# A change to a kernel

A Trainium2 kernel in raw Bass. Each change is traced through the code before it is run; then its result is given, and at the end why.

## The inputs

From the reference program:

~~~python
D_MODEL = 1024
BATCH = 1
SEQ = 512
DEPTH = 1
DEC_BATCH = 8
DEC_SEQ = 8
PAST_LEN = 2048
PAGE_SIZE = 128
HEAD_DIM = 64
MIX_WIDTH = D_MODEL
A_WIDTH = MIX_WIDTH // 2
B_WIDTH = MIX_WIDTH - A_WIDTH
A_HEADS = A_WIDTH // HEAD_DIM
B_HEADS = B_WIDTH // (2 * HEAD_DIM)
B_VDIM = 2 * HEAD_DIM
DILATIONS = ((128, 1), (512, 4), (2048, 16))
WINDOW_MAX = 2048
BAND_BLOCK = 128
D_FF = ((8 * D_MODEL // 3 + 127) // 128) * 128
ROPE_THETA = 10000.0
LN_EPS = 1e-5
RMS_EPS = 1e-5
DEEPNORM_ALPHA = (2.0 * DEPTH) ** 0.25
DEEPNORM_BETA = (8.0 * DEPTH) ** -0.25
FFN_RES = 0.5
N_ADA = 9
QKV_SPLITS = (A_WIDTH, 2 * A_WIDTH, 3 * A_WIDTH,
              3 * A_WIDTH + 2 * B_HEADS * HEAD_DIM,
              3 * A_WIDTH + 4 * B_HEADS * HEAD_DIM)
QKV_WIDTH = 3 * A_WIDTH + 4 * B_HEADS * HEAD_DIM + B_HEADS * B_VDIM
kernel_name = "hybrid_dilated_diff_attn_decoder_step"
_drawn_inputs = setup_inputs
def setup_inputs(seed: int = 0) -> dict:
    key = jax.random.key(seed)
    ks = jax.random.split(key, 24)
    f32 = jnp.float32
    n_pages = PAST_LEN // PAGE_SIZE
    n_pool = (DEC_BATCH * n_pages * 5) // 4
    w_buf = min(WINDOW_MAX, PAST_LEN)
    def nrm(k, shape, scale=1.0):
        return jax.random.normal(k, shape, f32) * scale
    perm = jax.random.permutation(ks[8], n_pool)
    page_table = perm[: DEC_BATCH * n_pages].reshape(DEC_BATCH, n_pages).astype(jnp.int32)
    return {
        "x_prompt": nrm(ks[0], (BATCH, SEQ, D_MODEL)),
        "x_sample": nrm(ks[1], (DEC_BATCH, DEC_SEQ, D_MODEL)),
        "c_prompt": nrm(ks[2], (BATCH, D_MODEL)),
        "c_sample": nrm(ks[3], (DEC_BATCH, D_MODEL)),
        "cache_win_k": nrm(ks[4], (DEPTH, DEC_BATCH, w_buf, A_HEADS, HEAD_DIM)),
        "cache_win_v": nrm(ks[5], (DEPTH, DEC_BATCH, w_buf, A_HEADS, HEAD_DIM)),
        "cache_diff_k": nrm(ks[6], (DEPTH, n_pool, PAGE_SIZE, B_HEADS, 2, HEAD_DIM)),
        "cache_diff_v": nrm(ks[7], (DEPTH, n_pool, PAGE_SIZE, B_HEADS, B_VDIM)),
        "page_table": page_table,
        "ln_g": 1.0 + nrm(ks[9], (DEPTH, 3, D_MODEL), 0.02),
        "ln_b": nrm(ks[10], (DEPTH, 3, D_MODEL), 0.02),
        "w_ada": nrm(ks[11], (DEPTH, D_MODEL, N_ADA * D_MODEL), D_MODEL ** -0.5),
        "b_ada": nrm(ks[12], (DEPTH, N_ADA * D_MODEL), 0.02),
        "ffn1_w_in": nrm(ks[13], (DEPTH, D_MODEL, 2 * D_FF), D_MODEL ** -0.5),
        "ffn1_w_out": nrm(ks[14], (DEPTH, D_FF, D_MODEL), DEEPNORM_BETA * D_FF ** -0.5),
        "ffn2_w_in": nrm(ks[15], (DEPTH, D_MODEL, 2 * D_FF), D_MODEL ** -0.5),
        "ffn2_w_out": nrm(ks[16], (DEPTH, D_FF, D_MODEL), DEEPNORM_BETA * D_FF ** -0.5),
        "w_qkv": nrm(ks[17], (DEPTH, D_MODEL, QKV_WIDTH), D_MODEL ** -0.5),
        "w_o": nrm(ks[18], (DEPTH, MIX_WIDTH, D_MODEL), DEEPNORM_BETA * MIX_WIDTH ** -0.5),
        "diff_lambda": nrm(ks[19], (DEPTH, 4, HEAD_DIM), 0.1),
        "subln_g": 1.0 + nrm(ks[20], (DEPTH, B_VDIM), 0.02),
    }
def setup_inputs(seed=0):
    import zlib
    import numpy as np
    out = dict(_drawn_inputs(seed))
    spreads = {}
    factors = {'diff_lambda': 3.619, 'subln_g': 29.619, 'cache_win_k': 3.828, 'cache_win_v': 3.541}
    for name, (base, spread) in spreads.items():
        noise = np.random.default_rng([zlib.crc32(name.encode()), seed]).standard_normal(out[name].shape)
        drawn = base * np.exp(spread * noise) if base else spread * noise
        out[name] = __import__('jax').numpy.asarray(drawn.astype(out[name].dtype))
    for name, factor in factors.items():
        out[name] = (out[name] * factor).astype(out[name].dtype)
    return out
~~~

## The kernel

This version passes the check below. Parts that the changes do not touch are left out, as marked.

~~~python
import math
from contextlib import ExitStack
import concourse.bass as bass
import numpy as np
from concourse import mybir
F32 = mybir.dt.float32
F32R = mybir.dt.float32r
I32 = mybir.dt.int32
ALU = mybir.AluOpType
ACT = mybir.ActivationFunctionType
AX_X = mybir.AxisListType.X
ds = bass.ds
P = 128
D = 1024
DB = D // P
NPR = 512
PT_ = NPR // P
NB = 8
NS = 8
# ... lines 20 to 25 stand in the diff
NC_ = 1 + NB
NM = 9
MODS_AHEAD = 2
MODS_WITHIN = NM - MODS_AHEAD
QW = 512
E = 64
# ... lines 32 to 40 left out
WCH = HB * P
# ... lines 42 to 80 left out
def build(nc, x_prompt, x_sample, c_prompt, c_sample, win_k, win_v, diff_k, diff_v, page_table, ln_g, ln_b,
# ... lines 82 to 84 left out
    with ExitStack() as ctx:
        sems = {}
        def sem(name):
            if name not in sems:
                sems[name] = ctx.enter_context(nc.semaphore(name))
            return sems[name]
        at = [nc.sbuf_base + (-nc.sbuf_base) % 64]
        def place(name, shape, dt=F32, offset=None):
            size = int(np.prod(shape[1:])) * 4
            where = at[0] if offset is None else offset
            if offset is None:
                at[0] += (size + 63) // 64 * 64
            assert where + size <= nc.sbuf_usable_end, name
            return nc.alloc_sbuf_tensor_at(name, shape, dt, offset=where), where + (size + 63) // 64 * 64
        ident, _ = place("ident", [P, P])
        one_d, _ = place("one_d", [P, P])
        one_v, _ = place("one_v", [P, P])
        modT, _ = place("modT", [P, NM, DB, NC_])
        colT, _ = place("colT", [P, 128])
# ... lines 104 to 109 stand in the diff
        w32, o = place("w32", [P, 2, WCH])
        wreg.append(o)
        whi, o = place("whi", [P, 2, WCH], F32R)
        wreg.append(o)
        wlo, treg = place("wlo", [P, 2, WCH], F32R)
        tmp, _ = place("tmp", [P, 4, T])
# ... lines 116 to 121 stand in the diff
        AHALF = DB // 2 * D * 4
        hslots, lslots = freg + FB * T * 4 - 2 * AHALF, fend - 2 * AHALF
        xtok, o = place("xtok", [P, PT_, D], offset=freg)
        cT, o = place("cT", [P, DB, 32], offset=o)
        assert o <= hslots
        wada = [place(f"wada{n}", [P, DB // 2, D], offset=(hslots, lslots)[n // 2] + n % 2 * AHALF)[0] for n in range(4)]
        xstok, o = place("xstok", [NSM, D], offset=freg + FB * T * 4)
        modrow, o = place("modrow", [P, 256], offset=max(o, freg + (FB + MODS_WITHIN) * T * 4))
        assert o <= lslots and freg + MODS_WITHIN * T * 4 <= freg + PT_ * D * 4
        ctok, o = place("ctok", [NC_, D], offset=hreg)
# ... lines 132 to 160 left out
        assert o <= hreg
        S = (S0, S1)
        PTp0, o = place("PTp0", [P, PT_, NPR], offset=wreg[0])
        VH0, o = place("VH0", [P, PT_, P], offset=o)
        assert o <= wreg[1]
        PP, o = place("PP", [P, 4, NPR], offset=wreg[1])
        QP, o = place("QP", [P, 2, 2, P], offset=o)
        assert o <= wreg[2]
# ... lines 169 to 174 stand in the diff
        ps = ctx.enter_context(nc.psum_tensor("ps", [P, 8, 512], F32))
        block = ctx.enter_context(nc.Block())
        def pairs(eng, n, body, tail=0, head=1):
            for s in range(2 * head):
                body(s, s % 2)
            with eng.Fori(head, n // 2 - tail) as i:
                body(2 * i, 0)
                body(2 * i + 1, 1)
            for s in range(n - 2 * tail, n):
                body(s, s % 2)
        class Weights:
            def __init__(self, name, chunks, width, before, run=0):
                self.chunks, self.width, self.before, self.base = chunks, width, before, run * chunks
                self.landed = [sem(f"{name}_landed{slot}") for slot in range(2)]
                self.hi, self.lo, self.used = sem(name + "_hi"), sem(name + "_lo"), sem(name + "_used")
# ... lines 190 to 195 left out
        def load_chunk(ph, c, slot, src, nk):
            if not (isinstance(c, int) and c < 2):
                nc.sync.wait_ge(ph.lo, ph.base + c - 1)
            elif ph.before:
                nc.sync.wait_ge(ph.before.lo, ph.before.base + ph.before.chunks - 1 + c)
            dst = w32[:, slot, 0:ph.width].rearrange("p (k n) -> p k n", k=nk)
            nc.sync.dma_start(dst, src).then_inc(ph.landed[slot], 16)
        def split_hi(ph, c, slot):
            n = c // 2 * 16 if isinstance(c, int) else (c - slot) * 8
            nc.scalar.wait_ge(ph.landed[slot], 8 * ph.base + n + 16)
            if not (isinstance(c, int) and c < 2):
                nc.scalar.wait_ge(ph.used, ph.base + c - 1)
            elif ph.before:
                nc.scalar.wait_ge(ph.before.used, ph.before.base + ph.before.chunks - 1 + c)
            w = ph.width
            nc.scalar.activation(whi[:, slot, 0:w], w32[:, slot, 0:w], ACT.Copy).then_inc(ph.hi, 1)
        def split_lo(ph, c, slot):
            nc.vector.wait_ge(ph.hi, ph.base + c + 1)
# ... lines 214 to 224 stand in the diff
                wl = wlo[:, slot, k * P:(k + 1) * P]
                for n, (w, x) in enumerate(((wh, xhi), (wh, xlo), (wl, xhi))):
                    for h in range(2):
                        m = pe.matmul(ps[:, banks + h, 0:TH], w, x[:, kk, h * TH:(h + 1) * TH],
                                      start=(kk == 0 and n == 0), stop=(kk == kall - 1 and n == 2))
            m.then_inc(ph.used, 1)
        def fuse_affine(st):
            eng = nc.gpsimd
            a, b = modT[:, 3 * st + 1, :, :], modT[:, 3 * st, :, :]
            wide = lambda c: colT[:, c + (st - 1) * DB:c + st * DB].unsqueeze(2).to_broadcast([P, DB, NC_])
            eng.tensor_tensor(fuse[:], a, wide(96), ALU.mult).then_inc(sem("fused"), 1)
            eng.wait_ge(sem("fused"), 3 * st - 2)
# ... lines 237 to 254 stand in the diff
                eng.scalar_tensor_tensor(out=tmp[:, d % 2, 0:NPR], in0=xT[:, d, 0:NPR], scalar=modT[:, 3 * st + 1, d, 0:1],
                                         in1=hhi[:, d, 0:NPR].bitcast(F32), op0=ALU.mult,
                                         op1=ALU.subtract).then_inc(sem("step_rest"), 1)
                if d == 3:
                    eng.wait_ge(sem("step_shi"), st + 1)
                    eng.tensor_tensor(hlo[:, :, NPR:T], tmp[:, 2, 0:DB * NSM].rearrange("p (d s) -> p d s", s=NSM),
                                      hhi[:, :, NPR:T].bitcast(F32), ALU.subtract).then_inc(sem("step_slo"), 1)
        def modulate_scalar(st):
            eng = nc.scalar
            def lower(d):
                eng.wait_ge(sem("step_rest"), st * DB + d + 1)
                eng.activation(hlo[:, d, 0:NPR], tmp[:, d % 2, 0:NPR], ACT.Identity, bias=modT[:, 3 * st, d, 0:1],
                               scale=1.0).then_inc(sem("step_hlo"), 1)
            if st == 0:
                eng.wait_ge(sem("mods"), 2)
            else:
                eng.wait_ge(sem("fused"), 3 * st)
            for d in range(DB):
                if st > 0:
                    eng.wait_ge(sem("step_nrm"), (st - 1) * DB + d + 1)
                else:
                    eng.wait_ge(sem("x_copied"), d + 1)
                eng.activation(hhi[:, d, 0:NPR], xT[:, d, 0:NPR], ACT.Identity, bias=modT[:, 3 * st, d, 0:1],
                               scale=modT[:, 3 * st + 1, d, 0:1]).then_inc(sem("step_hhi"), 1)
# ... lines 279 to 281 left out
                    eng.wait_ge(sem("step_sh"), 2 * st + 2)
# ... lines 283 to 285 left out
        def modulate_pool(st):
# ... lines 287 to 289 left out
                eng.wait_ge(sem("mods"), 2)
            else:
                eng.wait_ge(sem("step_snrm"), st)
            hs = tmp[:, 2, 0:DB * NSM].rearrange("p (d b s) -> p d b s", b=NB, s=NS)
            xs = xT[:, :, NPR:T].rearrange("p d (b s) -> p d b s", s=NS)
            wide = lambda i: modT[:, i, :, 1:NC_].unsqueeze(3).to_broadcast([P, DB, NB, NS])
            eng.tensor_tensor(hs, xs, wide(3 * st + 1), ALU.mult).then_inc(sem("step_sh"), 1)
            eng.wait_ge(sem("step_sh"), 2 * st + 1)
            eng.tensor_tensor(hs, hs, wide(3 * st), ALU.add).then_inc(sem("step_sh"), 1)
            eng.wait_ge(sem("step_sh"), 2 * st + 2)
            eng.wait_ge(sem("step_rest"), st * DB + DB)
            for d in range(DB):
# ... lines 302 to 340 stand in the diff
                                         op0=ALU.mult, op1=ALU.add)
                eng.scalar_tensor_tensor(out=xT[:, d, TH:NPR], in0=ps[:, b + 1, 0:NPR - TH], scalar=gate,
                                         in1=xT[:, d, TH:NPR], op0=ALU.mult, op1=ALU.add)
                if d >= 1:
                    eng.wait_ge(sem("step_res"), st * DB + d)
                gs = tmp[:, 2, 0:NSM].rearrange("p (b s) -> p b s", s=NS)
                eng.tensor_tensor(gs, ps[:, b + 1, NPR - TH:TH].rearrange("p (b s) -> p b s", s=NS),
                                  modT[:, i_gate, d, 1:NC_].unsqueeze(2).to_broadcast([P, NB, NS]),
                                  ALU.mult).then_inc(sem("step_gs"), 1)
                eng.wait_ge(sem("step_gs"), st * DB + d + 1)
                eng.tensor_tensor(xT[:, d, NPR:T], xT[:, d, NPR:T], tmp[:, 2, 0:NSM],
                                  ALU.add).then_inc(sem("step_res"), 1)
                if n_half == 2 and 2 * d + 3 < n:
# ... lines 354 to 413 stand in the diff
        def ffn_in_scalar(st, ffn, ph):
            eng = nc.scalar
            def body(j, par):
                last = isinstance(j, int) and j == FB - 1
                if not last:
                    split_hi(ph, 2 * j + 2, 0)
                eng.wait_ge(ph.used, ph.base + 2 * j + 1)
                if not (isinstance(j, int) and j < 2):
                    eng.wait_ge(sem("ffn_mul"), ffn * FB + j - 1)
                eng.activation(tmp[:, par, :].rearrange("p (h t) -> p h t", h=2), ps[:, 0:2, 0:TH],
                               ACT.Silu).then_inc(sem("ffn_silu"), 1)
                if not last:
                    split_hi(ph, 2 * j + 3, 1)
                if ffn == 0 and isinstance(j, int) and j < MODS_WITHIN:
                    ada_row(MODS_AHEAD + j)
                eng.wait_ge(sem("ffn_mul"), ffn * FB + j + 1)
                eng.activation(ffhi[:, ds(j, 1), :].rearrange("p a t -> p (a t)"), tmp[:, 2 + par, :],
                               ACT.Copy).then_inc(sem("ffn_ffhi"), 1)
            pairs(eng, FB, body, tail=1, head=ADA_PAIRS if ffn == 0 else 1)
        def ffn_in_vector(st, ffn, ph):
            eng = nc.vector
            def body(j, par):
                last = isinstance(j, int) and j == FB - 1
                if not last:
                    split_lo(ph, 2 * j + 2, 0)
                eng.wait_ge(ph.used, ph.base + 2 * j + 2)
                eng.wait_ge(sem("ffn_silu"), ffn * FB + j + 1)
                if not (isinstance(j, int) and j < 2):
                    eng.wait_ge(sem("ffn_fflo"), ffn * FB + j - 1)
                half = lambda ap: ap.rearrange("p (h t) -> p h t", h=2)
                eng.tensor_tensor(half(tmp[:, 2 + par, :]), half(tmp[:, par, :]), ps[:, 2:4, 0:TH],
                                  ALU.mult).then_inc(sem("ffn_mul"), 1)
                if ffn == 0 and isinstance(j, int) and 1 <= j <= MODS_WITHIN:
                    ada_vector(MODS_AHEAD + j - 1)
                if not last:
                    split_lo(ph, 2 * j + 3, 1)
                eng.wait_ge(sem("ffn_ffhi"), ffn * FB + j + 1)
                eng.tensor_tensor(fflo[:, ds(j, 1), :].rearrange("p a t -> p (a t)"), tmp[:, 2 + par, :],
                                  ffhi[:, ds(j, 1), :].rearrange("p a t -> p (a t)").bitcast(F32),
                                  ALU.subtract).then_inc(sem("ffn_fflo"), 1)
            pairs(eng, FB, body, tail=1, head=ADA_PAIRS if ffn == 0 else 1)
        def ffn_loads(ffn, ph_in, ph_out, w_in, w_out):
# ... lines 456 to 458 left out
            def body(j, par):
                for gu in range(2):
                    load_chunk(ph_in, 2 * j + gu, gu, wi[:, :, ds(j * P + gu * FF, P)], DB)
                    if ffn == 0 and isinstance(j, int) and 1 <= j < NM - MODS_AHEAD - 1:
                        ada_load(2 * (j + MODS_AHEAD + 1) + gu)
                if ffn == 0 and isinstance(j, int) and j == 0:
                    for n in range(4):
                        ada_load(2 * MODS_AHEAD + n)
# ... lines 467 to 478 left out
        def ada_products(i, kh):
            pe = nc.tensor
            if kh == 0 and i >= 2:
                pe.wait_ge(sem("mod_row"), i - 1)
            n = 2 * i + kh
            pe.wait_ge(sem(f"ada_landed{n % 4}"), 16 * (n // 4 + 1))
            for k in range(4 * kh, 4 * kh + 4):
                for j in range(4):
                    m = pe.matmul(ps[32 * j:32 * j + 32, 4 + i % 2, 0:256], cT[:, k, :],
                                  wada[n % 4][:, k % 4, j * 256:(j + 1) * 256], start=(k == 0), stop=(k == DB - 1),
                                  tile_position=(0, 32 * j))
            m.then_inc(sem("ada_used"), 1)
# ... lines 491 to 504 left out
        def ada_vector(i):
# ... lines 506 to 510 left out
            eng.tensor_tensor(dst, src, b, ALU.add).then_inc(sem("mod_bias"), 1)
            eng.wait_ge(sem("mod_bias"), i + 1)
            a, m = {0: (0.0, 1.0), 1: (1.0, 1.0), 2: (0.0, (0.5, 1.0, 0.5)[i // 3])}[i % 3]
            eng.tensor_scalar(modT[:, i, :, :], modT[:, i, :, :], a, m, ALU.add, ALU.mult).then_inc(sem("mods"), 1)
        def start_sync():
# ... lines 516 to 523 left out
            eng.dma_start(lamb[:].rearrange("p a b -> p (a b)"),
                          diff_lambda.rearrange("l a e -> l (a e)").to_broadcast([P, 4 * E])).then_inc(sem("lam_landed"), 16)
            eng.dma_start(pages[:], page_table.rearrange("b n -> (b n)").unsqueeze(0)).then_inc(sem("pages"), 16)
            eng.dma_start(xtok[:], x_prompt.rearrange("b (t p) d -> p (b t) d", p=P)).then_inc(sem("x_landed"), 16)
            eng.dma_start(xstok[:], x_sample.rearrange("b s d -> (b s) d")).then_inc(sem("x_landed"), 16)
            for n in range(2 * MODS_AHEAD):
                ada_load(n)
        def start_pool():
            eng = nc.gpsimd
            eng.memset(cT[:], 0.0).then_inc(sem("pool_set"), 1)
# ... lines 534 to 539 stand in the diff
            pe.wait_ge(sem("csil"), 1)
            for k in range(DB):
                m = pe.transpose(ps[:, 0, k * 16:k * 16 + NC_], csil[:, k * P:(k + 1) * P], ident[0:NC_, 0:NC_])
            m.then_inc(sem("c_turned"), 1)
            pe.wait_ge(sem("rows_landed"), 64)
            pe.transpose(ps[:, 7, 0:121], rows[0:121, :], ident[0:121, 0:121]).then_inc(sem("rows_turned"), 1)
            pe.wait_ge(sem("x_landed"), 32)
            for k in range(DB):
                m = pe.transpose(ps[:, 3, k * NSM:(k + 1) * NSM], xstok[:, k * P:(k + 1) * P], ident[0:NSM, 0:NSM])
# ... lines 549 to 563 left out
        def start_scalar():
# ... lines 565 to 567 left out
            eng.wait_ge(sem("pool_set"), 1)
# ... lines 569 to 572 left out
            eng.activation(stat[:, 0:2], stat[:, 0:2], ACT.Exp).then_inc(sem("lam_exp"), 1)
            for k in range(DB):
                eng.wait_ge(sem("x_turned"), k + 1)
                eng.activation(xT[:, k, 0:NPR], ps[:, k % 3, :], ACT.Copy).then_inc(sem("x_copied"), 1)
            for i in range(MODS_AHEAD):
                ada_row(i)
        def start_vector():
# ... lines 580 to 582 left out
            eng.tensor_tensor(lamp[:], l4[:, :, 0, :], l4[:, :, 1, :], ALU.mult).then_inc(sem("lam_mul"), 1)
            eng.wait_ge(sem("lam_mul"), 1)
            eng.reduce_sum(stat[:, 0:2], lamp[:], AX_X).then_inc(sem("lam_dots"), 1)
# ... lines 586 to 589 left out
            eng.tensor_copy(xT[:, :, NPR:T], ps[:, 3, :].rearrange("p (k s) -> p k s", s=NSM)).then_inc(sem("xs_copied"), 1)
            eng.wait_ge(sem("lam_exp"), 1)
            eng.tensor_tensor(stat[:, 2:3], stat[:, 1:2], stat[:, 0:1], ALU.subtract).then_inc(sem("lam_sub"), 1)
            eng.wait_ge(sem("lam_sub"), 1)
            eng.tensor_scalar(stat[:, 3:4], stat[:, 2:3], -LAM_INIT, None, ALU.add).then_inc(sem("lam"), 1)
# ... lines 595 to 597 left out
            eng.wait_ge(sem("mods"), MODS_AHEAD)
            eng.wait_ge(sem("xs_copied"), 1)
        ROTS = (0, 1, 3, 4)
        VS = (2, 5)
# ... lines 602 to 605 left out
        def qkv_sync():
# ... lines 607 to 614 left out
            def store(g):
                op, os_ = (flat(a) for a in outs[g])
                ready = "rot" if g in ROTS else "vout"
                base = (ROTS if g in ROTS else VS).index(g) * (PT_ + 1)
                for t in range(PT_ + 1):
                    eng.wait_ge(sem(ready), (base + t + 1) * (2 if g in ROTS else 1))
# ... lines 621 to 624 left out
            for g in range(6):
                for c in range(4):
                    load_chunk(qkv, 4 * g + c, c % 2, w[:, 2 * c:2 * c + 2, g * QW:(g + 1) * QW], 2)
                if g == 0:
                    eng.wait_ge(out1.used, 2 * DB)
# ... lines 630 to 645 left out
            m.then_inc(sem("qk_turned"), 1)
        def tile_summed(eng, g, t):
            if t < PT_:
                eng.wait_ge(sem("qkv_sum"), PT_ * g + t + 1)
            else:
# ... lines 651 to 657 stand in the diff
                        slot = c % 2
                        pe.wait_ge(qkv.lo, 4 * g + c + 1)
                        if g == 0:
# ... lines 661 to 666 stand in the diff
                                    pe.wait_ge(sem("qkv_read"), ROTS.index(g0) * (PT_ + 1) + t0 + 1)
                                else:
                                    pe.wait_ge(sem("vout"), VS.index(g0) * (PT_ + 1) + t0 + 1)
                            for k in range(2):
                                kk = 2 * c + k
                                wh = whi[:, slot, k * QW:(k + 1) * QW]
                                wl = wlo[:, slot, k * QW:(k + 1) * QW]
                                for x, w, n3 in ((hhi, wh, 0), (hlo, wh, 1), (hhi, wl, 2)):
                                    m = pe.matmul(ps[0:n, qkv_bank(g, t), :], x[:, kk, t * P:t * P + n], w,
# ... lines 676 to 678 left out
                        m.then_inc(qkv.used, 1)
# ... lines 680 to 682 left out
        def qkv_scalar():
            eng = nc.scalar
            def copy_turned(g, t):
# ... lines 686 to 690 left out
                eng.activation(dst, src, ACT.Copy, scale=(SCALE if g in (0, 3) else 1.0)).then_inc(sem("qk_copied"), 1)
# ... lines 692 to 707 left out
        def qkv_vector():
            eng = nc.vector
            def rotate(g, t):
# ... lines 711 to 718 left out
                eng.tensor_tensor(half(0), src, tab(0), ALU.mult).then_inc(sem("rope_cos"), 1)
                eng.tensor_tensor(half(1), src, tab(1), ALU.mult).then_inc(sem("qkv_read"), 1)
# ... lines 721 to 798 left out
        def attend_sync():
# ... lines 800 to 803 left out
            def load(b, i, is_v):
# ... lines 805 to 815 left out
                slot = kv(2 * is_v + c % 2)
# ... lines 817 to 828 left out
            def body(b, run):
                for i in quarters(b):
                    if alive(b):
                        load(b, i, 0)
                    if isinstance(b, int) and b == 0 and i == 1:
                        eng.wait_ge(sem("qk_turned"), 4 * (PT_ + 1))
                        eng.wait_ge(sem("kept1"), 16 * (PT_ + 1))
                        eng.wait_ge(sem("kept4"), 16 * (PT_ + 1))
                        eng.dma_start(new_ab[:].rearrange("p a b c -> p (a b c)"), new_ab_d).then_inc(sem("new_masks"), 16)
                    vb, vi = back(b, i, LAG)
                    if alive(vb):
                        load(vb, vi, 1)
# ... lines 841 to 843 left out
        def attend_pool():
# ... lines 845 to 852 left out
            def body(b, run):
                pm = mixer_of(b, run)
                for i in quarters(b):
                    if not alive(b):
                        continue
                    m, c = divmod(i, 4)
                    n = QUARTERS * b + i
                    if c == 0:
                        if positive(n - 4):
                            eng.wait_ge(sem("d_sc"), n - 4)
                        for h in range(2):
                            r = slice(h * E, (h + 1) * E)
                            eng.tensor_copy(QB[r, m, :, h * NS:(h + 1) * NS],
                                            QT[r, 4 * m:4 * m + 4, ds(b * NS + NPR, NS)]).then_inc(sem("d_qb"), 1)
                        eng.wait_ge(sem("d_qb"), 4 * b + 2 * m + 2)
                    h, q = step_of(pm, i)
                    r = slice(h * E, (h + 1) * E)
                    if positive(n - 1):
                        eng.wait_ge(sem("p_score"), n - 1)
                    eng.tensor_copy(QP[r, h, q % 2, :], QT[r, ds(b, 1), q * P:(q + 1) * P].rearrange("p a t -> p (a t)")).then_inc(sem("p_query"), 1)
                    eng.wait_ge(sem("p_query"), n + 1)
                    if pm == 1 and i == 6 or pm == 0 and i in (2, 6):
                        hd = head_of(pm, b, i)
                        if positive(hd - (pm == 0)):
                            eng.wait_ge(sem("p_pv"), hd - (pm == 0))
                        if pm == 1:
                            src = V[:, 1, 0:PT_, ds(b * P - 4 * P, P)]
                        else:
                            src = V[:, 0, 0:PT_, ds(b * P + i // 4 * E, E)]
                        eng.tensor_copy(head_values(pm, i)[:, :, 0:(P if pm else E)], src).then_inc(sem("p_values"), 1)
                        eng.wait_ge(sem("p_values"), hd + 1)
            over_sequences(eng, body)
        def attend_tensor():
# ... lines 886 to 899 left out
            def scores(b, i):
# ... lines 901 to 906 left out
                for f in range(4):
                    mm = pe.matmul(ps[32 * f:32 * f + 32, 2, 0:w], QB[:, m, f, :], KC[:, f, 0:w], start=True, stop=True,
                                   tile_position=(0, 32 * f))
                mm.then_inc(sem("d_sc"), 1)
            def scores_new(b, i):
# ... lines 912 to 914 left out
                for f in range(4):
                    mm = pe.matmul(ps[32 * f:32 * f + 32, 5, 0:NSM], QB[:, m, f, :], KT[:, 4 * m + f, NPR:T], start=True, stop=True,
                                   tile_position=(0, 32 * f))
# ... lines 918 to 933 left out
            def values(b, i):
# ... lines 935 to 940 left out
                for k in range(CH[m][c]):
                    tile = tile0(m, c) + k
                    kw = keys_of(m, tile)
                    for f in range(4):
                        mm = pe.matmul(ps[32 * f:32 * f + 32, 4, 0:P], PTd[0:kw, tile, 32 * f:32 * f + 32],
                                       kv(2 + c % 2)[0:kw, k, f * P:(f + 1) * P], start=(tile == 0), stop=(tile == sum(CH[m]) - 1),
                                       tile_position=(0, 32 * f), skip_group_check=True)
                    if tile == 0:
                        for f in range(4):
                            pe.matmul(ps[32 * f:32 * f + 32, 4, 0:P], PTd[0:NSM, NPAGE, 32 * f:32 * f + 32],
                                      V[0:NSM, m, PT_, f * P:(f + 1) * P], start=False, stop=False,
                                      tile_position=(0, 32 * f), skip_group_check=True)
# ... lines 953 to 973 left out
            def prompt_values(b, i, pm):
# ... lines 975 to 981 left out
                for kt in range(PT_):
                    wv = P if pm else E
                    out = ps[:, 7, kt * P:NPR] if pm else ps[i // 4 * E:(i // 4 + 1) * E, 7, kt * P:NPR]
                    mm = pe.matmul(out, head_values(pm, i)[:, kt, 0:wv], turned(pm, i)[:, kt, kt * P:NPR], start=(kt == 0), stop=(kt == PT_ - 1),
                                   skip_group_check=True)
                mm.then_inc(sem("p_pv"), 1)
            def body(b, run):
# ... lines 989 to 1023 left out
        def attend_scalar():
# ... lines 1025 to 1064 left out
            def body(b, run):
                for i in quarters(b):
                    lb, li = back(b, i, LAG)
                    tb, ti = back(b, i, 1)
                    if alive(b):
                        evacuate(b, i, 0)
                        prompt_exp(b, i, mixer_of(b, run))
                    if alive(lb):
                        copy_weights(lb, li, False)
                    if alive(lb) and li % 4 == 0:
                        copy_weights(lb, li, True)
                    if alive(b):
                        evacuate(b, i, 2)
                    if alive(tb) and is_turn(mixer_of(tb, run), ti):
                        prompt_copy(tb, ti, mixer_of(tb, run))
                    if i % 4 == 0 and alive(tb):
                        exp(tb, ti // 4)
                    if norm_head(b, i, run, 3):
                        eng.wait_ge(sem("p_out"), b + 4)
                        eng.activation(rms, QT[:, ds(b - 1, 1), 0:NPR].rearrange("p a t -> p (a t)"), ACT.Square).then_inc(sem("r_sq"), 1)
                    if norm_head(b, i, run, 4):
                        eng.wait_ge(sem("r_mean"), b - 4)
                        eng.activation(rms, ps[:, 7, :], ACT.Sqrt, bias=stat[:, 5:6], scale=1.0).then_inc(sem("r_std"), 1)
# ... lines 1088 to 1090 left out
        def attend_vector():
# ... lines 1092 to 1110 left out
            def prompt_norm(b, i, pm):
# ... lines 1112 to 1116 left out
                own, first = PP[:, i % 4, 0:w], PP[:, (i - 1) % 4, 0:w]
# ... lines 1118 to 1129 left out
            def top(b, i):
                m, c = divmod(i, 4)
                w, o = chunk_keys(m, c), key0(m, tile0(m, c))
                bias = past_a[:, o:o + w] if m == 0 else zeros[:, 0:w]
# ... lines 1134 to 1136 left out
            def body(b, run):
# ... lines 1138 to 1281 left out
        def _(sp):
# ... lines 1283 to 1293 left out
        def _(pool):
            start_pool()
            modulate_pool(0)
            pool.wait_ge(sem("mods"), NM)
            pool.wait_ge(sem("step_xa"), DB)
# ... lines 1299 to 1306 left out
        def _(act):
# ... lines 1308 to 1323 left out
        def _(dve):
# ... lines 1325 to 1329 left out
            dve.wait_ge(sem("mods"), NM)
# ... lines 1331 to 1341 left out
        def _(pe):
# ... lines 1343 to 1377 left out
~~~

## The check

Each version is built for the chip and then run in the instruction-level simulator with its race detector on. The run must end, and the outputs must be finite and agree with the reference within bounds. A version can fail by a data race, a semaphore race, a deadlock, NaN or inf, wrong values, a read of memory that it has not written, or a refusal by the build. The simulator fills memory that was never written with NaN and refuses most reads of bytes that still belong to an earlier tile. The race detector takes semaphore waits and drains, with what follows from them, as order. Queue order serves between TensorE's matmuls and transposes, except in the row-tile case below; on another engine it does not order a compute instruction's write after an earlier compute instruction's read, whatever the distance. It also counts as data races, when nothing orders them, two engines on one PSUM bank and 32-partition quadrant, reads included; two matmuls from different row tiles of one tiling mode into one bank and quadrant; and two Pool instructions in which different Q7 cores both read or both write the same 16 partitions, the cores being counted from each operand's start partition. A wait on an engine's compute instruction covers its earlier compute instructions. Most reads of SBUF or PSUM bytes last written under another tensor's name are refused, padding included.

## Change 1, to the kernel above

~~~diff
--- before.py
+++ after.py
@@ -20,6 +20,7 @@
 NSM = NB * NS
 T = NPR + NSM
 TH = T // 2
+TQ = T // 4
 FF = 2816
 FB = FF // P
 HB = FB // 2
@@ -104,6 +105,8 @@
         stat, _ = place("stat", [P, 64])
         colA, _ = place("colA", [P, 48])
         fuse, _ = place("fuse", [P, DB, NC_])
+        one_h, _ = place("one_h", [P, P])
+        sel, _ = place("sel", [P, 4, P])
         pages, _ = place("pages", [1, NB * NPAGE], I32)
         xT, _ = place("xT", [P, DB, T])
         wreg = [at[0]]
@@ -116,6 +119,7 @@
         hreg = at[0]
         hhi, _ = place("hhi", [P, DB, T], F32R)
         hlo, hend = place("hlo", [P, DB, T], F32R)
+        sqh, _ = place("sqh", [P, DB, T], offset=hreg)
         freg = at[0]
         ffhi, _ = place("ffhi", [P, FB, T], F32R)
         fflo, fend = place("fflo", [P, FB, T], F32R)
@@ -169,6 +173,7 @@
         PTp1, o = place("PTp1", [P, PT_, NPR], offset=wreg[2])
         VH1, o = place("VH1", [P, PT_, P], offset=o)
         assert o <= treg
+        sqf, o = place("sqf", [P, DB, T], offset=freg)
         ytok, o = place("ytok", [P, PT_ + 1, D], offset=freg)
         def kv(slot):
             return kv01[:, slot] if slot < 2 else kv23[:, slot - 2]
@@ -214,11 +219,21 @@
             w = ph.width
             nc.vector.tensor_tensor(wlo[:, slot, 0:w], w32[:, slot, 0:w], whi[:, slot, 0:w].bitcast(F32),
                                     ALU.subtract).then_inc(ph.lo, 1)
-        def chunk_products(ph, slot, nk, xhi, xlo, k0, kall, banks, halves=None):
+        def block_products(ph, slot, k, xhi, xlo, kk, kall, banks, h):
+            m = None
+            wh = whi[:, slot, k * P:(k + 1) * P]
+            wl = wlo[:, slot, k * P:(k + 1) * P]
+            for n, (w, x) in enumerate(((wh, xhi), (wh, xlo), (wl, xhi))):
+                m = nc.tensor.matmul(ps[:, banks + h, 0:TH], w, x[:, kk, h * TH:(h + 1) * TH],
+                                     start=(kk == 0 and n == 0), stop=(kk == kall - 1 and n == 2))
+            return m
+        def chunk_products(ph, slot, nk, xhi, xlo, k0, kall, banks, halves=None, middle=None):
             pe = nc.tensor
             m = None
             for k in range(nk):
                 kk = k0 + k
+                if middle and k == middle[0]:
+                    middle[1]()
                 if halves:
                     pe.wait_ge(sem(halves[0]), halves[1] + kk + 1)
                 wh = whi[:, slot, k * P:(k + 1) * P]
@@ -237,18 +252,38 @@
             eng.tensor_tensor(b, b, fuse[:], ALU.add).then_inc(sem("fused"), 1)
             eng.tensor_tensor(a, a, wide(72), ALU.mult).then_inc(sem("fused"), 1)
             eng.wait_ge(sem("fused"), 3 * st)
+        def centre(st, d):
+            eng = nc.vector
+            if d == 0:
+                eng.wait_ge(sem("step_mean"), st + 1)
+                eng.wait_ge(sem("step_sq"), (st + 1) * DB)
+            eng.tensor_tensor(xT[:, d, 0:NPR], xT[:, d, 0:NPR], ps[:, 6, 0:NPR], ALU.subtract).then_inc(sem("step_cen"), 1)
+        def centre_samples(st):
+            nc.vector.tensor_tensor(xT[:, :, NPR:T], xT[:, :, NPR:T],
+                                    ps[:, 4, TQ:TQ + NSM].unsqueeze(1).to_broadcast([P, DB, NSM]),
+                                    ALU.subtract).then_inc(sem("step_scen"), 1)
+        def normalise(st, d):
+            eng = nc.vector
+            if d == 0:
+                eng.wait_ge(sem("step_bc"), st + 1)
+            eng.wait_ge(sem("step_cen"), st * DB + d + 1)
+            eng.tensor_tensor(xT[:, d, 0:NPR], xT[:, d, 0:NPR], ps[:, 7, 0:NPR], ALU.mult).then_inc(sem("step_nrm"), 1)
+        def normalise_samples(st):
+            eng = nc.vector
+            eng.wait_ge(sem("step_scen"), st + 1)
+            eng.tensor_tensor(xT[:, :, NPR:T], xT[:, :, NPR:T],
+                              ps[:, 5, TQ:TQ + NSM].unsqueeze(1).to_broadcast([P, DB, NSM]),
+                              ALU.mult).then_inc(sem("step_snrm"), 1)
         def modulate_vector(st):
             eng = nc.vector
-            def normalise(d):
-                if st > 0:
-                    eng.tensor_tensor(xT[:, d, 0:NPR], xT[:, d, 0:NPR], tmp[:, 3, 0:NPR], ALU.mult).then_inc(sem("step_nrm"), 1)
             if st > 0:
-                eng.tensor_tensor(xT[:, :, NPR:T], xT[:, :, NPR:T], tmp[:, 3, NPR:T].unsqueeze(1).to_broadcast([P, DB, NSM]),
-                                  ALU.mult).then_inc(sem("step_snrm"), 1)
-            normalise(0)
+                normalise(st - 1, 0)
+                normalise_samples(st - 1)
             for d in range(DB):
-                if d + 1 < DB:
-                    normalise(d + 1)
+                if st > 0 and d + 1 < DB:
+                    if d + 1 >= CENTRED:
+                        centre(st - 1, d + 1)
+                    normalise(st - 1, d + 1)
                 eng.wait_ge(sem("step_hhi"), st * DB + d + 1)
                 if d >= 2:
                     eng.wait_ge(sem("step_hlo"), st * DB + d - 1)
@@ -302,39 +337,95 @@
                 g = colA[:, (st - 1) * DB + d:(st - 1) * DB + d + 1] if st else ALPHA
                 b = colA[:, 24 + (st - 1) * DB + d:25 + (st - 1) * DB + d] if st else 0.0
                 eng.tensor_scalar(xT[:, d, :], xT[:, d, :], g, b, ALU.mult, ALU.add).then_inc(sem("step_xa"), 1)
+        def squares(st):
+            return sqf if st == 1 else sqh
         def project_tensor(st, ph, nk_chunk, n_half, xhi, xlo, halves=None):
             pe = nc.tensor
             kall = nk_chunk * n_half
-            def body(d, par):
-                if not (isinstance(d, int) and d < 2):
+            def quarter(j):
+                return slice(32 * j, 32 * j + 32), slice(j * TQ, (j + 1) * TQ)
+            def shift():
+                pe.wait_ge(sem("step_acc"), st * (DB - 1) + 3)
+                pe.matmul(ps[:, 6, 0:NPR], one_h[:], tmp[:, 3, 0:NPR], start=True, stop=True)
+                pe.matmul(ps[:, 4, 0:NSM], one_h[:], tmp[:, 3, NPR:T], start=True, stop=True).then_inc(sem("step_s"), 1)
+            def variance(d):
+                pe.wait_ge(sem("step_sq"), st * DB + d + 1)
+                for j in range(4):
+                    r, c = quarter(j)
+                    m = pe.matmul(ps[r, 5, 0:TQ], one_d[:, 0:32], squares(st)[:, d, c], start=(d == 0), stop=(d == DB - 1),
+                                  tile_position=(0, 32 * j))
+                m.then_inc(sem("step_var"), 1)
+            def mean_quarters(x, first):
+                for j in range(4):
+                    r, c = quarter(j)
+                    m = pe.matmul(ps[r, 4, 0:TQ], one_d[:, 0:32], x[:, c], start=first, stop=not first,
+                                  tile_position=(0, 32 * j), skip_group_check=True)
+                return m
+            def mean_samples(x, first):
+                return pe.matmul(ps[:, 4, TQ:TQ + NSM], one_d[:], x[:, NPR:T], start=False, stop=not first, skip_group_check=True)
+            def mean_wide(x, first):
+                return pe.matmul(ps[:, 6, 0:NPR], one_d[:], x[:, 0:NPR], start=first, stop=not first)
+            for d in range(DB):
+                if d >= 2:
                     pe.wait_ge(sem("step_res"), st * DB + d - 1)
                 for hh in range(n_half):
-                    slot = hh if n_half == 2 else par
+                    slot = hh if n_half == 2 else d % 2
                     pe.wait_ge(ph.lo, ph.base + n_half * d + hh + 1)
-                    first = isinstance(d, int) and d == 0
-                    chunk_products(ph, slot, nk_chunk, xhi, xlo, hh * nk_chunk, kall, 2 * par, halves if first else None)
-            pairs(pe, DB, body)
+                    chunk_products(ph, slot, nk_chunk, xhi, xlo, hh * nk_chunk, kall, 2 * (d % 2), halves if d == 0 else None,
+                                   (5, shift) if n_half == 1 and d == 4 else None)
+                    if n_half == 2 and hh == 0 and d == 4:
+                        shift()
+                    if n_half == 2 and hh == 0 and d == 7:
+                        for v in range(6):
+                            variance(v)
+                if n_half == 1 and d == 6:
+                    for v in range(4):
+                        variance(v)
+            for v in range(6 if n_half == 2 else 4, DB - 1):
+                variance(v)
             pe.wait_ge(sem("step_acc"), (st + 1) * (DB - 1))
-            for h in range(2):
-                m = pe.matmul(ps[:, 4 + h, 0:TH], one_d[:], tmp[:, 3, h * TH:(h + 1) * TH], start=True, stop=True)
-            m.then_inc(sem("step_mean"), 1)
-            for d in range(DB):
-                pe.wait_ge(sem("step_sq"), st * DB + d + 1)
-                for h in range(2):
-                    m = pe.matmul(ps[:, 6 + h, 0:TH], one_d[:], tmp[:, d % 3, h * TH:(h + 1) * TH],
-                                  start=(d == 0), stop=(d == DB - 1))
-                m.then_inc(sem("step_var"), 1)
+            mean_quarters(tmp[:, 3, :], True)
+            mean_samples(tmp[:, 3, :], True)
+            mean_wide(tmp[:, 3, :], True)
+            pe.wait_ge(sem("step_res"), (st + 1) * DB)
+            mean_quarters(xT[:, DB - 1, :], False)
+            mean_samples(xT[:, DB - 1, :], False).then_inc(sem("step_mq"), 1)
+            mean_wide(xT[:, DB - 1, :], False).then_inc(sem("step_mean"), 1)
+            variance(DB - 1)
+            pe.wait_ge(sem("step_rs"), st + 1)
+            for j in range(3):
+                pe.matmul(ps[:, 7, j * TQ:(j + 1) * TQ], sel[:, j, :], tmp[:, 1, 0:TQ], start=True, stop=True)
+            pe.matmul(ps[:, 7, 3 * TQ:NPR], sel[:, 3, :], tmp[:, 1, 0:NPR - 3 * TQ], start=True, stop=True)
+            pe.matmul(ps[:, 5, TQ:TQ + NSM], sel[:, 3, :], tmp[:, 1, NPR - 3 * TQ:TQ], start=True,
+                      stop=True).then_inc(sem("step_bc"), 1)
+        CENTRED = 3
         def project_vector(st, ph, n_half, i_gate, after):
             eng = nc.vector
             n = DB * n_half
+            def shift(d):
+                eng.wait_ge(sem("step_xa"), st * DB + d + 1)
+                eng.tensor_tensor(xT[:, d, 0:NPR], xT[:, d, 0:NPR], ps[:, 6, 0:NPR], ALU.subtract).then_inc(sem("step_sub"), 1)
+            def shift_samples(d0):
+                eng.tensor_tensor(xT[:, d0:d0 + 4, NPR:T], xT[:, d0:d0 + 4, NPR:T],
+                                  ps[:, 4, 0:NSM].unsqueeze(1).to_broadcast([P, 4, NSM]),
+                                  ALU.subtract).then_inc(sem("step_sub"), 1)
             if n_half == 2:
                 split_lo(ph, 0, 0)
                 split_lo(ph, 1, 1)
             for d in range(DB):
                 if n_half == 2 and 2 * d + 2 < n:
                     split_lo(ph, 2 * d + 2, 0)
+                if d == DB - 1 and after:
+                    split_lo(after, 0, 0)
+                if d == 4:
+                    eng.wait_ge(sem("step_s"), st + 1)
+                    for later in range(4, DB):
+                        shift(later)
+                    shift_samples(4)
                 eng.wait_ge(ph.used, ph.base + n_half * (d + 1))
                 eng.wait_ge(sem("step_xa"), st * DB + d + 1)
+                if d >= 4:
+                    eng.wait_ge(sem("step_sub"), 10 * st + 5)
                 b = 2 * (d % 2)
                 gate = modT[:, i_gate, d, 0:1]
                 eng.scalar_tensor_tensor(out=xT[:, d, 0:TH], in0=ps[:, b, 0:TH], scalar=gate, in1=xT[:, d, 0:TH],
@@ -354,60 +445,103 @@
                     split_lo(ph, 2 * d + 3, 1)
                 if n_half == 1 and d + 2 < n:
                     split_lo(ph, d + 2, d % 2)
-                if d >= 1:
+                accs = st * (DB - 1)
+                if d == 4:
+                    eng.wait_ge(sem("step_acc"), accs + 3)
+                    eng.scalar_tensor_tensor(out=tmp[:, 3, 0:NPR], in0=ps[:, 6, 0:NPR], scalar=-4.0, in1=tmp[:, 3, 0:NPR],
+                                             op0=ALU.mult, op1=ALU.add)
+                    eng.scalar_tensor_tensor(out=tmp[:, 3, NPR:T], in0=ps[:, 4, 0:NSM], scalar=-4.0, in1=tmp[:, 3, NPR:T],
+                                             op0=ALU.mult, op1=ALU.add).then_inc(sem("step_acc"), 1)
+                    for earlier in range(4):
+                        shift(earlier)
+                    shift_samples(0)
+                if 1 <= d < DB - 1:
                     if d >= 2:
-                        eng.wait_ge(sem("step_acc"), st * (DB - 1) + d - 1)
+                        eng.wait_ge(sem("step_acc"), accs + d - (d < 4))
                     eng.wait_ge(sem("step_res"), st * DB + d + 1)
                     eng.tensor_tensor(tmp[:, 3, :], xT[:, 0, :] if d == 1 else tmp[:, 3, :], xT[:, d, :],
                                       ALU.add).then_inc(sem("step_acc"), 1)
             if after:
-                split_lo(after, 0, 0)
-            eng.wait_ge(sem("step_mean"), st + 1)
-            halves = lambda ap: ap.rearrange("p (h t) -> p h t", h=2)
-            for d in range(DB):
-                eng.tensor_tensor(halves(xT[:, d, :]), halves(xT[:, d, :]), ps[:, 4:6, 0:TH],
-                                  ALU.subtract).then_inc(sem("step_cen"), 1)
-            if after:
                 split_lo(after, 1, 1)
+            eng.wait_ge(sem("step_msq"), st + 1)
+            eng.wait_ge(sem("step_var"), (st + 1) * DB)
+            eng.tensor_tensor(tmp[:, 0, TQ:2 * TQ], ps[:, 5, 0:TQ], tmp[:, 0, 0:TQ], ALU.subtract).then_inc(sem("step_vv"), 1)
+            centre(st, 0)
             eng.wait_ge(sem("step_std"), st + 1)
-            eng.reciprocal(tmp[:, 3, :], tmp[:, 3, :]).then_inc(sem("step_rs"), 1)
-            eng.wait_ge(sem("step_rs"), st + 1)
+            eng.reciprocal(tmp[:, 1, 0:TQ], tmp[:, 0, 2 * TQ:3 * TQ]).then_inc(sem("step_rs"), 1)
+            centre_samples(st)
+            for d in range(1, DB if st == 2 else CENTRED):
+                centre(st, d)
             if st == 2:
-                for d in range(DB):
-                    eng.tensor_tensor(xT[:, d, :], xT[:, d, :], tmp[:, 3, :], ALU.mult).then_inc(sem("step_nrm"), 1)
+                normalise(st, 0)
+                normalise_samples(st)
+                for d in range(1, DB):
+                    normalise(st, d)
         def project_scalar(st, ph, n_half, i_ln, after):
             eng = nc.scalar
-            for c in range(0 if n_half == 2 else 2, DB * n_half):
+            n = DB * n_half
+            def square(d):
+                eng.wait_ge(sem("step_sub"), 10 * st + 10)
+                eng.wait_ge(sem("step_res"), st * DB + d + 1)
+                eng.activation(squares(st)[:, d, :], xT[:, d, :], ACT.Square).then_inc(sem("step_sq"), 1)
+            eng.activation(stat[:, 60:61], stat[:, 5:6], ACT.Sqrt)
+            for c in range(0 if n_half == 2 else 2, n):
                 split_hi(ph, c, c % 2)
+                if n_half == 2 and c >= 11:
+                    for d in {11: (0, 1), 12: (2, 3), 13: (4,), 14: (), 15: (5,)}[c]:
+                        square(d)
+                if n_half == 1 and c == 7:
+                    for d in range(5):
+                        square(d)
             if after:
                 split_hi(after, 0, 0)
+            for d in (6,) if n_half == 2 else (5, 6):
+                square(d)
+            if after:
                 split_hi(after, 1, 1)
-            for d in range(DB):
-                eng.wait_ge(sem("step_cen"), st * DB + d + 1)
-                if d >= 3:
-                    eng.wait_ge(sem("step_var"), st * DB + d - 2)
-                eng.activation(tmp[:, d % 3, :], xT[:, d, :], ACT.Square).then_inc(sem("step_sq"), 1)
-            eng.wait_ge(sem("step_var"), st * DB + DB)
-            eng.activation(tmp[:, 3, :].rearrange("p (h t) -> p h t", h=2), ps[:, 6:8, 0:TH], ACT.Sqrt,
-                           bias=stat[:, 5:6], scale=1.0).then_inc(sem("step_std"), 1)
+            square(DB - 1)
+            eng.wait_ge(sem("step_mq"), st + 1)
+            eng.activation(tmp[:, 0, 0:TQ], ps[:, 4, 0:TQ], ACT.Square).then_inc(sem("step_msq"), 1)
+            eng.wait_ge(sem("step_vv"), st + 1)
+            eng.activation(tmp[:, 0, 2 * TQ:3 * TQ], tmp[:, 0, TQ:2 * TQ], ACT.Sqrt, bias=stat[:, 5:6],
+                           scale=1.0).then_inc(sem("step_std"), 1)
             for d in range(DB if st == 2 else 0):
+                eng.wait_ge(sem("step_snrm"), st + 1)
                 eng.wait_ge(sem("step_nrm"), st * DB + d + 1)
                 g = colT[:, 72 + i_ln * DB + d:73 + i_ln * DB + d]
                 b = colT[:, 96 + i_ln * DB + d:97 + i_ln * DB + d]
                 eng.activation(xT[:, d, :], xT[:, d, :], ACT.Identity, bias=b, scale=g).then_inc(sem("step_x"), 1)
         def ffn_in_tensor(st, ffn, ph):
             pe = nc.tensor
-            pe.wait_ge(sem("step_slo"), st + 1)
+            def first_pair():
+                if ffn == 0:
+                    ada_products(MODS_AHEAD, 0)
+                    ada_products(MODS_AHEAD, 1)
+                for k in range(DB + 2):
+                    for gu in range(2):
+                        if k == 0:
+                            pe.wait_ge(ph.lo, ph.base + gu + 1)
+                        if k < DB:
+                            pe.wait_ge(sem("step_hlo"), st * DB + k + 1)
+                            block_products(ph, gu, k, hhi, hlo, k, DB, 2 * gu, 0)
+                    for gu in range(2):
+                        if k >= 2:
+                            if k == 2:
+                                pe.wait_ge(sem("step_slo"), st + 1)
+                            m = block_products(ph, gu, k - 2, hhi, hlo, k - 2, DB, 2 * gu, 1)
+                            if k == DB + 1:
+                                m.then_inc(ph.used, 1)
             def body(j, par):
                 mod = MODS_AHEAD + j if ffn == 0 and isinstance(j, int) else NM
+                if isinstance(j, int) and j == 0:
+                    first_pair()
+                    return
                 for gu in range(2):
                     if mod < NM:
                         ada_products(mod, gu)
-                    if not (isinstance(j, int) and j < 1):
-                        pe.wait_ge(sem("ffn_mul" if gu else "ffn_silu"), ffn * FB + j)
+                    pe.wait_ge(sem("ffn_mul" if gu else "ffn_silu"), ffn * FB + j)
                     pe.wait_ge(ph.lo, ph.base + 2 * j + gu + 1)
-                    first = isinstance(j, int) and j == gu == 0
-                    chunk_products(ph, gu, DB, hhi, hlo, 0, DB, 2 * gu, ("step_hlo", st * DB) if first else None)
+                    chunk_products(ph, gu, DB, hhi, hlo, 0, DB, 2 * gu)
                     if gu == 0 and MODS_AHEAD < mod <= NM and isinstance(j, int) and j <= MODS_WITHIN and ffn == 0:
                         ada_turn(mod - 1 if mod < NM else NM - 1)
             pairs(pe, FB, body, head=ADA_PAIRS if ffn == 0 else 1)
@@ -534,6 +668,12 @@
             eng.memset(one_d[:], 1.0 / D).then_inc(sem("pool_set"), 1)
             eng.memset(one_v[:], 1.0 / P).then_inc(sem("pool_set"), 1)
             eng.memset(stat[:, 5:6], LN_EPS).then_inc(sem("pool_set"), 1)
+            eng.memset(one_h[:], 2.0 / D).then_inc(sem("pool_set"), 1)
+            eng.memset(sel[:], 0.0).then_inc(sem("pool_set"), 1)
+            eng.wait_ge(sem("pool_set"), 6)
+            for j in range(4):
+                eng.memset(sel[32 * j:32 * j + 1, j, :], 1.0).then_inc(sem("pool_set"), 1)
+            eng.wait_ge(sem("pool_set"), 10)
         def start_tensor():
             pe = nc.tensor
             pe.wait_ge(sem("ident_landed"), 16)
@@ -651,7 +791,6 @@
                 eng.wait_ge(qkv.used, 4 * g + 4)
         def qkv_tensor():
             pe = nc.tensor
-            pe.wait_ge(sem("step_slo"), 2)
             for g in range(7):
                 for c in range(4):
                     if g < 6:
@@ -661,6 +800,8 @@
                             pe.wait_ge(sem("step_hlo"), DB + 2 * c + 2)
                         for t in range(PT_ + 1):
                             n = tokens(t)
+                            if g == 0 and c == 0 and t == PT_:
+                                pe.wait_ge(sem("step_slo"), 2)
                             if c == 0 and 5 * g + t >= 6:
                                 g0, t0 = divmod(5 * g + t - 6, 5)
                                 if g0 in ROTS:
~~~

### Trace

**Step 1. The hunks.**
- `TQ = T // 4` = 144 (T = 576, TH = 288, NSM = 64).
- New SBUF tensors `one_h` and `sel`, 2.5 KiB per partition.
- `sqh` is laid over `hhi` (offset `hreg`); `sqf` at `freg`, over `ffhi`/`ytok`.
- `block_products` is new; `chunk_products` gains a `middle` hook.
- `centre`, `normalise` and their sample forms read banks 6, 7, 4, 5; semaphores `step_cen`, `step_scen`, `step_bc`, `step_nrm`, `step_snrm`.
- `project_tensor`: unrolled; `shift` writes banks 6, 4; `variance` bank 5; means banks 4, 6; broadcasts banks 7, 5.
- `project_vector`: early subtraction (`step_s`, `step_sub`), altered `step_acc` chain, `step_vv`, `step_rs`.
- `project_scalar`: squares into `sqh`/`sqf`, a dummy Sqrt into `stat[:, 60:61]`, `step_msq`, `step_std`.
- `ffn_in_tensor`: `first_pair`, with `step_slo` moved later.
- `start_pool`: memsets, `pool_set` up to 10.
- `qkv_tensor`: `step_slo` wait moved to t = PT_.

**Step 2. Semaphore counts.** `step_acc`: adds at d = 1..6 give 6, the correction at d = 4 gives 1, total 7 = DB − 1, matching `(st + 1) * (DB - 1)`. The wait `accs + d - (d < 4)` is 1 at d=2, 2 at d=3, 4 at d=4 (the correction), 5, 6. `step_sub`: 4 + 1 + 4 + 1 = 10 per stage, matching `10 * st + 5` and `10 * st + 10`. `step_sq`: squares 0-5, 6, 7 (n_half 2) or 0-4, 5, 6, 7 (n_half 1), 8 each. `step_var` 8. `step_cen`: 0, 1, 2 in `project_vector`, 3..7 in `modulate_vector` (at st = 2 all eight in `project_vector`), 8 in order. `ph.used` gets 2 in `first_pair`. All agree.

**Step 3. Can the shift deadlock?** n_half = 2: PE runs chunk 8, then waits `step_acc` 3. DVE gives that at the end of d=3, needing `used` 8 and `split_lo(9)`, which needs `hi` of chunk 9, needing `used` 8. All are available. DVE at d=4 first does `split_lo(10)` (needs `used` 9, chunk 8 done), then waits `step_s`. ACT waits `step_sub` 10 only after `split_hi(11)`; DVE reaches 10 after `split_lo(11)`. n_half = 1: the hook sits inside chunk 4; `step_acc` 3 needs `split_lo(5)`, needing `used` 4, already given. At d=7 `split_lo(after, 0, 0)` needs ACT past `square(5)`, which needs `step_res` 6, already given. No cycle forms.

**Step 4. Squares over live operands?** st = 0, 2: `sqh` overwrites `hhi`, last read by the FFN-in matmuls; `square` waits `step_sub` from DVE, which waited on later PE `used` counts. st = 1: `sqf` is at `freg`, written from c = 7 on; what the output projection reads as `xhi`/`xlo` is in omitted lines. Each `variance(d)` waits `step_sq` d+1, so the bytes are written as `sqh`/`sqf` first. Rewriting `hhi` follows `step_nrm`, which follows `step_bc`, issued after `variance(7)`.

**Step 5. PE writes to banks 4 and 6 against DVE reads.** The shift results are read by DVE up to `shift_samples(0)` at d=4. `mean_quarters` waits `step_acc` 7, the DVE add at d=6, which covers those reads. The shift's own writes against the prior stage's `centre` reads of bank 6: it waits `step_acc` from later DVE work. Ordered both ways.

**Step 6. Written-bits in bank 4.** Per the Trainium skill, "PSUM — Partial Sum Buffer", a first matmul clears the bits of the whole bank on the quadrants it writes. Four `mean_quarters(..., True)` clear all quadrants; `mean_samples` with `start=False` finds columns 144:208 clear and overwrites; the second round adds. In bank 5 the final broadcast has `start=True` on columns 144:208 after variance has closed and after `step_rs`, which follows DVE's read of `ps[:, 5, 0:TQ]`. The quarters are column tiles in row tile 0, so no row-tile conflict arises.

**Step 7. ACT and DVE on bank 4.** ACT reads `ps[:, 4, 0:TQ]` → `step_msq`. DVE's `centre_samples` reads `ps[:, 4, TQ:TQ + NSM]` after waiting `step_msq`. ACT's read waits `step_mq`, after PE's last write of bank 4. DVE's `centre` reads bank 6 while PE writes banks 5, 7: different banks, and `step_mean` is waited. `normalise_samples` reads bank 5 after `normalise(.., 0)` waited `step_bc`. The banks stay apart.

**Step 8. Same-engine hazards on `xT`, DVE.** `shift(earlier)` at d=4 rewrites `xT[:, 0..3]`, last read by the adds; `step_acc` `accs + 3` is waited just before. `shift(later)` follows Pool through `step_xa`; `shift_samples(4)` comes after all four waits. The residual at d ≥ 4 waits `step_sub` +5. The correction writes `tmp[:, 3]`, read by PE's shift (`step_s` waited) and by add 3 (waited). `centre(st, 0)` waits `step_sq` 8 (ACT's reads; ACT waited `step_res` 8 and `step_sub` 10) and `step_mean` (PE's read of `xT[:, 7]`); later `centre` and `centre_samples` inherit these. The DVE adds reading `xT[:, d]` are covered through `step_mean` ← `step_acc` 7. `normalise` waits `step_cen`.

**Step 9. `tmp[:, 0]` and `tmp[:, 1]`.** `tmp[:, 0, 0:TQ]` ACT → DVE by `step_msq`; `TQ:2TQ` by `step_vv`; `2TQ:3TQ` by `step_std`; `tmp[:, 1, 0:TQ]` → PE by `step_rs`. Next, `modulate_vector` writes `tmp[:, d % 2, 0:NPR]` after `step_hhi`, which follows `step_nrm` ← `step_bc` ← `step_rs`, so PE's and DVE's reads are finished. `modulate_pool` writes `tmp[:, 2]` after `step_snrm`. The removed trailing `step_rs` wait is replaced by `step_bc`.

**Step 10. Values.** s = (2/D)·Σ over blocks 0-3 (512 features), their mean per token. `tmp3 − 4s` plus shifted blocks 4-6, plus block 7 through PE, gives the mean m of the shifted x. Variance = E[x'²] − m², small cancellation. Quarter j holds tokens 144j.., and `sel[32j, j, :] = 1` broadcasts partition 32j. Prompt tokens 432-511 are quarter 3 columns 0:80 (512 − 432), samples 80:144. All 128 partitions of `tmp[:, 1, 0:TQ]` are written and finite, so the zeros of `sel` meet no NaN.

**Step 11. Pool constants and the dummy Sqrt.** The first memset plus three plus two gives 6, then 10. The `sel` ones start at partitions 0/32/64/96 with one partition each; counted from the start partition each is core 0 on distinct partitions, and the wait for 6 orders them after the zeroing. Readers follow through `step_xa`. The printed wait `pool_set` ≥ 1 is met by the first memset in queue order. The Sqrt reads `stat[:, 5:6]`; ACT has waited Pool's `step_sh` in `modulate_scalar`, issued after `pool_set` 10. Its output column is rewritten each stage on ACT, with many self-covering waits between (`step_vv` ← `step_msq`). Any other use of column 60 would lie in omitted lines.

**Step 12. `first_pair`.** Both `ada_products(2, ·)` precede chunk 0; their loads are issued at j=0 after chunks 0, 1. Half 0 reads tokens 0:288, no samples; half 1 waits `step_slo`, which follows `step_shi`. Banks 0-3 were last read by DVE's residual, covered by `step_hlo`. The two `used` increments come at k = 9 in order. `CENTRED` is bound before the closures run. In qkv only tile t = 4 reads sample columns, and it waits `step_slo` 2.

**Step 13. Weighing.** No certain fault appears in the printed lines. The riskiest new access is the `sqf`/`sqh` overlay, closed for `sqh` by `eng.wait_ge(sem("step_sub"), 10 * st + 10)` and resting for `sqf` partly on omitted lines; bank 4's shared use is closed by the `step_msq` wait. Space growth of 2.5 KiB cannot be totalled. The version is expected to pass.

Verdict before the run: it passes the check (chance of passing: 66 in 100).

### Result

The version passed the check. It also gave the right result on a Trainium2 chip.

## Why change 1 passed

A near version failed with a data race:

~~~text
RaceCondition: Serialization hazard (Pool instruction with Q7 core 0 writing SBUF partitions 32-47 then Pool instruction with Q7 core 2 writing SBUF partitions 32-47): the earlier instruction is Pool instruction #12 and engine Pool is only synchronized with Pool instructions through #10 when the current instruction issues; two Q7 cores both reading, or both writing, the same 16 SBUF partitions at the same time can corrupt data and hang the Pool engine (seen on trn2 hardware). Make the Pool engine wait for the earlier instruction's completion before it issues the current one.
Earlier instruction:
[cut]
~~~

From that version to this one:

~~~diff
--- before.py
+++ after.py
@@ -362,7 +362,8 @@
                                   tile_position=(0, 32 * j), skip_group_check=True)
                 return m
+            def mean_samples(x, first):
+                return pe.matmul(ps[:, 4, TQ:TQ + NSM], one_d[:], x[:, NPR:T], start=False, stop=not first, skip_group_check=True)
             def mean_wide(x, first):
-                pe.matmul(ps[:, 6, 0:NPR], one_d[:], x[:, 0:NPR], start=first, stop=not first)
-                return pe.matmul(ps[:, 4, TQ:TQ + NSM], one_d[:], x[:, NPR:T], start=False, stop=not first, skip_group_check=True)
+                return pe.matmul(ps[:, 6, 0:NPR], one_d[:], x[:, 0:NPR], start=first, stop=not first)
             for d in range(DB):
                 if d >= 2:
@@ -385,7 +386,9 @@
             pe.wait_ge(sem("step_acc"), (st + 1) * (DB - 1))
             mean_quarters(tmp[:, 3, :], True)
+            mean_samples(tmp[:, 3, :], True)
             mean_wide(tmp[:, 3, :], True)
             pe.wait_ge(sem("step_res"), (st + 1) * DB)
-            mean_quarters(xT[:, DB - 1, :], False).then_inc(sem("step_mq"), 1)
+            mean_quarters(xT[:, DB - 1, :], False)
+            mean_samples(xT[:, DB - 1, :], False).then_inc(sem("step_mq"), 1)
             mean_wide(xT[:, DB - 1, :], False).then_inc(sem("step_mean"), 1)
             variance(DB - 1)
@@ -515,6 +518,4 @@
                     ada_products(MODS_AHEAD, 0)
                     ada_products(MODS_AHEAD, 1)
-                if ffn > 0:
-                    pe.wait_ge(sem("ffn_mul"), ffn * FB)
                 for k in range(DB + 2):
                     for gu in range(2):
@@ -673,4 +674,5 @@
             for j in range(4):
                 eng.memset(sel[32 * j:32 * j + 1, j, :], 1.0).then_inc(sem("pool_set"), 1)
+            eng.wait_ge(sem("pool_set"), 10)
         def start_tensor():
             pe = nc.tensor
~~~

The place most at risk was the tail of `start_pool`. The change adds four `eng.memset(sel[32 * j:32 * j + 1, j, :], 1.0)`. The rule comes from the message and the check: two Q7 cores writing the same 16 partitions need a wait, and cores are counted from each operand's start partition. So core 0 runs each memset, and j = 1 is core 0 writing in partitions 32-47. The four land in four different 16-partition groups, so they do not clash with each other, and `wait_ge(sem("pool_set"), 6)` orders them after `memset(sel[:], 0.0)`.

The next Pool compute instruction is a different case. It is likely `eng.tensor_tensor(hs, xs, wide(3 * st + 1), ALU.mult)` in `modulate_pool(0)`, since the message does not name the pair. It starts at partition 0, so core 2 writes partitions 32-47. The tensors differ, but the hazard goes by partition group. The printed wait before it, on `mods`, is not a Pool semaphore.

The near version had no wait after the loop: Pool was synchronized only through #10, while the earlier write was #12. This version adds `eng.wait_ge(sem("pool_set"), 10)` (6 + 4 increments), which closes it. The kernel before the change had no such offset memsets in the printed lines. The hazard is real on trn2; no chip run of the near version is shown.

The trace in hindsight. Two sentences are false in part, and neither changes the verdict. Step 3, under n_half = 1, says that `split_lo(after, 0, 0)` needs ACT past `square(5)` and `step_res` 6; that holds for n_half = 2, while for n_half = 1 `split_hi(after, 0, 0)` follows `square(4)`, which needs `step_res` 5. Step 12 says that banks 0-3 were last read by DVE's residual; before the first FFN no residual has run, and the last printed readers are ACT's copies of `ps[:, k % 3, :]` and DVE's copy of `ps[:, 3, :]`, which `step_hlo` also covers.

Step 11 held the deciding place but only half argued it. It counted `pool_set` to 6 and 10 correctly and checked the `sel` memsets against each other and against the zeroing. It did not test core 0 against core 2 in the next full-width Pool instruction, and used the wait for 10 only to order the Sqrt's read of `stat[:, 5:6]`. Step 13 named the overlays as riskiest instead.

Steps 4 (`sqf` against the projection's inputs) and 11 (column 60 of `stat`) rested on left-out lines; step 13 could not total the space. The pass settles all three for this check.

To carry over. When a change adds Pool instructions whose operand starts at a partition other than 0, count the Q7 cores from that start. Then check that a wait on their completion comes before the next Pool instruction that writes the same 16 partitions from another core, even in a different tensor.
